# A change to a kernel

A Trainium2 kernel in raw Bass. Each change is traced through the code before it is run; then its result is given, and at the end why.

## The inputs

From the reference program:

~~~python
D_MODEL = 1024
BATCH = 1
SEQ = 1024
DEPTH = 1
CTX_LEN = 256
GRID_W = 64
CHUNK = 64
EPS = 1e-6
GLA_HEADS = 4
GLA_DK = 64
GLA_DV = 128
GLA_INNER = GLA_HEADS * GLA_DV
GLA_RANK = 16
GLA_GATE_NORM = 16.0
SSD_HEADS = 8
SSD_P = 64
SSD_N = 64
SSD_GROUPS = 2
SSD_INNER = SSD_HEADS * SSD_P
SSD_CONV_DIM = SSD_INNER + 2 * SSD_GROUPS * SSD_N
CONV_K = 3
D_MIX = GLA_INNER + SSD_INNER
D_FF = -(-8 * D_MODEL // (3 * 256)) * 256
PROJ_SIZES = (GLA_HEADS * GLA_DK, GLA_HEADS * GLA_DK, GLA_INNER, GLA_INNER, 2 * GLA_RANK,
              SSD_INNER, SSD_CONV_DIM, 2 * SSD_HEADS)
D_IN_PROJ = sum(PROJ_SIZES)
PROJ_SPLITS = tuple(int(s) for s in np.cumsum(PROJ_SIZES)[:-1])
DEPTH_2 = 2
N_META = 16
POOL_WIDTH = D_MODEL // 2
POOL_WINDOWS = (2, 4, 8, 16)
POOL_GROUPS = len(POOL_WINDOWS)
POOL_GROUP_DIM = POOL_WIDTH // POOL_GROUPS
N_HEADS = 8
QK_NOPE_DIM = 64
QK_ROPE_DIM = 32
QK_HEAD_DIM = QK_NOPE_DIM + QK_ROPE_DIM
V_HEAD_DIM = 64
MLA_WIDTH = N_HEADS * V_HEAD_DIM
def setup_inputs(seed=0):
    out = dict(first_inputs(seed))
    for name, value in second_inputs(seed + 1).items():
        if name != "x":
            out[name + "_2"] = value
    return out
def setup_inputs(seed=0):
    import zlib
    import numpy as np
    out = dict(_drawn_inputs(seed))
    spreads = {}
    factors = {'ctx': 2.94,
     'c_ctx': 4.583,
     'conv_b': 5.998,
     'gla_bg_f': 3.611,
     'gla_bg_b': 3.731,
     'meta_tokens_2': 6.7,
     'norm_gain_2': 8.0,
     'pool_scale_2': 8.0,
     'q_a_norm_gain_2': 8.0,
     'kv_a_norm_gain_2': 8.0,
     'w_q_b_2': 3.538,
     'q_norm_gain_2': 8.0,
     'k_norm_gain_2': 8.0}
    for name, (base, spread) in spreads.items():
        noise = np.random.default_rng([zlib.crc32(name.encode()), seed]).standard_normal(out[name].shape)
        drawn = base * np.exp(spread * noise) if base else spread * noise
        out[name] = __import__('jax').numpy.asarray(drawn.astype(out[name].dtype))
    for name, factor in factors.items():
        out[name] = (out[name] * factor).astype(out[name].dtype)
    return out
~~~

## The kernel

This version passes the check below. Parts that the changes do not touch are left out, as marked.

~~~python
import concourse.bass as bass
from concourse import mybir
from contextlib import ExitStack
ALU = mybir.AluOpType
ACT = mybir.ActivationFunctionType
AX = mybir.AxisListType
F32 = mybir.dt.float32
F32R = mybir.dt.float32r
BF16 = mybir.dt.bfloat16
I32 = mybir.dt.int32
NCTX, NLAT, NT = 256, 1024, 1280
NM = 16
L2 = NLAT + NM
NTB = 9
# ... lines 15 to 27 left out
UNITS = {
# ... lines 29 to 45 left out
    for k, nk, c, n in UNITS[name]:
# ... lines 47 to 59 left out
ROWS = {}
# ... lines 61 to 71 left out
    def up(self, *step, by=1):
        self.n += by
        if step:
            self.mark(*step)
        return self.sem, by
    def mark(self, *step):
        assert step not in self.said, step
        self.said.add(step)
        self.at[step] = self.n
# ... lines 81 to 90 left out
        self.engine, self.ins = engine, ins
    def then_inc(self, sem, by):
        if self.ins is not None:
            self.ins.then_inc(sem, by)
        self.engine.last = (sem, self.engine.raised.get(sem.num, 0) + by)
        self.engine.raised[sem.num] = self.engine.last[1]
class Engine:
    def __init__(self, e=None):
        self.e, self.seen, self.raised, self.last = e, {}, {}, None
    def wait_ge(self, sem, v):
        if v > self.seen.get(sem.num, 0):
            self.seen[sem.num] = v
            if self.e is not None:
                self.e.wait_ge(sem, v)
# ... lines 105 to 108 left out
    def matmul(self, out, w, x, start, stop):
        return Issued(self, self.e and self.e.matmul(out, w, x, start=start, stop=stop, skip_group_check=True))
    def transpose(self, out, a, ident):
        return Issued(self, self.e and self.e.transpose(out, a, ident))
    def activation(self, out, a, func, scale=1.0, bias=None):
        e = self.own()
        if bias is None:
            return Issued(self, e and e.activation(out, a, func, scale=scale))
        return Issued(self, e and e.activation(out, a, func, bias=bias, scale=scale))
# ... lines 118 to 157 left out
        self.ins = ins
    def then_inc(self, sem, by):
        if self.ins is not None:
            self.ins.then_inc(sem, by)
class Banks:
    def __init__(self):
        self.of = {}
# ... lines 165 to 167 left out
    def take(self, key, count, *step, n=1, align=1, among=range(8)):
        ring = tuple(among)
        k = self.k.get(ring, 0) % len(ring)
        while k + n > len(ring) or k % align:
            k = (k + 1) % len(ring)
        self.k[ring] = k + n
        b = ring[k]
        self.of[key] = b
        free = [self.leave[b + i] for i in range(n) if self.leave[b + i] is not None]
        for i in range(n):
            self.leave[b + i] = (count, step)
        return b, [c[s] for c, s in free]
class Weights:
    NS, NH = 3, 4
    def __init__(self, S, H, L, land, hi, lo, aps):
        self.S, self.H, self.L, self.land, self.hi, self.lo, self.aps = S, H, L, land, hi, lo, aps
        self.seq, self.half, self.by, self.last, self.count = [], [], {}, {}, 0
# ... lines 185 to 188 left out
    def take(self, key, name, i, raw, count, *step):
        u = self.u
        self.u += 1
        if u == len(self.seq):
            self.seq.append((name, i, raw))
            self.half.append(self.count)
            self.count += not raw
        assert self.seq[u] == (name, i, raw)
        self.last[key] = u
        self.by[u] = (count, step)
        return u
# ... lines 200 to 202 left out
    def staged(self, u):
        k, nk, c, n = self.shape(u)
        return self.S[:, u % self.NS, 0:nk * n]
    def halves(self, u):
        k, nk, c, n = self.shape(u)
        return [x[:, self.half[u] % self.NH, 0:nk * n] for x in (self.H, self.L)]
    def used(self, u):
        count, step = self.by[u]
# ... lines 211 to 216 left out
def sp_weights(e, W, upto):
    while W.sp_u <= min(upto, len(W.seq) - 1):
# ... lines 219 to 221 left out
        k, nk, c, n = UNITS[name][i]
# ... lines 223 to 231 left out
def act_weights(e, W, upto):
    while W.hi_u <= min(upto, len(W.seq) - 1):
        u = W.hi_u
        W.hi_u += 1
        if W.seq[u][2]:
            continue
        e.wait_ge(*W.land[u % W.NS][u])
        v = W.half_before(u)
        if v is not None:
            e.wait_ge(*W.used(v))
        e.copy(W.halves(u)[0], W.staged(u)).then_inc(*W.hi.up(u))
def dve_weights(e, W, upto):
    while W.lo_u <= min(upto, len(W.seq) - 1):
        u = W.lo_u
        W.lo_u += 1
        if W.seq[u][2]:
            if W.seq[u][0] == "wm" and W.seq[u][1] >= 16:
                W.rows(e, W.seq[u][1])
            continue
        hi, lo = W.halves(u)
        v = W.half_before(u)
        if v is not None:
            e.wait_ge(*W.used(v))
# ... lines 255 to 261 stand in the diff
        k1, nk, c, w = UNITS[name][i]
        u = W.take(key, name, i, False, done, "unit", W.u)
# ... lines 264 to 287 stand in the diff
            if 0 <= i - k < n:
                yield k, i - k, i
# ... lines 290 to 297 left out
def mixer(K):
    nc, I, W, bank, psum, C, R, P = K.nc, K.I, K.W, K.bank, K.psum, K.C, K.R, K.P
# ... lines 300 to 306 left out
    with ExitStack() as fk:
        fk.enter_context(nc.sbuf_tensor("below_halves", [128, 23312], F32))
        hh = fk.enter_context(nc.sbuf_tensor("hh", [128, 8, 512], F32R))
        hl = fk.enter_context(nc.sbuf_tensor("hl", [128, 8, 512], F32R))
    with ExitStack() as fk:
        fk.enter_context(nc.sbuf_tensor("below_junk", [128, 14608], F32))
# ... lines 313 to 315 left out
    def cut(x, off, shape):
        n = 1
        for d_ in shape:
            n *= d_
        x = x[:, off:off + n]
        if len(shape) == 2:
            return x.rearrange("p (a b) -> p a b", b=shape[1])
        if len(shape) == 3:
            return x.rearrange("p (a b c) -> p a b c", b=shape[1], c=shape[2])
        if len(shape) == 4:
            return x.rearrange("p (a b c d) -> p a b c d", b=shape[1], c=shape[2], d=shape[3])
        return x
# ... lines 328 to 356 left out
    with ExitStack() as fk:
        fk.enter_context(nc.sbuf_tensor("below_outputs", [128, 16640], F32))
        K.yhl = [[fk.enter_context(nc.sbuf_tensor(f"y{ch}_{n}", [128, 8, 512], F32R)) for n in ("hi", "lo")]
# ... lines 360 to 377 left out
        c0 = ROWS["c"][0]
# ... lines 379 to 383 left out
        c0 = ROWS["c"][0]
# ... lines 385 to 399 left out
        A = smod.act
# ... lines 401 to 416 left out
        D = smod.dve
# ... lines 418 to 437 left out
        todo = [("norm", ch + 1, s) for s in NORM] if ch < 2 else [("conv", *c) for c in CONV]
        heads = 6 if ch else 5
        n = [0]
        def tick():
            n[0] += 1
            k = 1 if ch < 2 else 0 if n[0] <= heads else 2
            out, todo[:k] = todo[:k], []
            return out
# ... lines 446 to 464 left out
    W.rows = late_row
    def pe_root(e, ch):
        N = chunks[ch][2]
        b, free = bank.take(("root", ch), sproj.act, "root", ch)
# ... lines 469 to 473 left out
        T, A, D = sssd.pe, sssd.act, sssd.dve
# ... lines 475 to 495 left out
        T, A, D = sssd.pe, sssd.act, sssd.dve
# ... lines 497 to 513 left out
        T, A, D = sssd.pe, sssd.act, sssd.dve
# ... lines 515 to 534 left out
        T, D, A = sproj.pe, sproj.dve, sproj.act
        pe_root(e, 0)
        for ch, (src, s0, N, base) in enumerate(chunks):
# ... lines 538 to 542 left out
            def rhs(ci, k):
                return hh[:, k, 0:N], hl[:, k, 0:N], D["lo", ch, k]
# ... lines 545 to 583 left out
        T, D, A, G = sproj.pe, sproj.dve, sproj.act, sproj.pool
# ... lines 585 to 621 left out
        for ch, (src, s0, N, base) in enumerate(chunks):
# ... lines 623 to 669 left out
        T, D, A = sproj.pe, sproj.dve, sproj.act
# ... lines 671 to 723 left out
        for ch, (src, s0, N, base) in enumerate(chunks):
# ... lines 725 to 747 left out
        T, D, A, G = sproj.pe, sproj.dve, sproj.act, sproj.pool
# ... lines 749 to 756 left out
        for ch, (src, s0, N, base) in enumerate(chunks):
# ... lines 758 to 788 left out
        T, D = sgla.pe, sgla.dve
# ... lines 790 to 796 left out
        T, A, D = sgla.pe, sgla.act, sgla.dve
# ... lines 798 to 807 left out
        T, A, D, G = sssd.pe, sssd.act, sssd.dve, sssd.pool
# ... lines 809 to 903 left out
        T, A, D = sgla.pe, sgla.act, sgla.dve
# ... lines 905 to 910 left out
        e.activation(w, w, ACT.Exp, scale=-1.0).then_inc(*A.up())
# ... lines 912 to 918 left out
        T, A, D, G = sssd.pe, sssd.act, sssd.dve, sssd.pool
# ... lines 920 to 963 left out
        T, A, D = sgla.pe, sgla.act, sgla.dve
# ... lines 965 to 972 left out
        T, A, D, G = sssd.pe, sssd.act, sssd.dve, sssd.pool
# ... lines 974 to 993 left out
                e.tensor_copy(dst, ps).then_inc(*D.up("st", n))
# ... lines 995 to 999 left out
                e.tensor_tensor(dst, dst, ps, ALU.add).then_inc(*D.up("st", n))
# ... lines 1001 to 1080 left out
        T, A, D, G = sssd.pe, sssd.act, sssd.dve, sssd.pool
# ... lines 1082 to 1110 left out
        D = sssd.dve
# ... lines 1112 to 1122 left out
        T, A, D = sgla.pe, sgla.act, sgla.dve
# ... lines 1124 to 1149 left out
        T, A, D = sgla.pe, sgla.act, sgla.dve
# ... lines 1151 to 1169 left out
        T, A, D = sgla.pe, sgla.act, sgla.dve
# ... lines 1171 to 1203 left out
        lo, s = q4 * 512, n % 2
# ... lines 1205 to 1219 left out
        T, A, D, G = sgla.pe, sgla.act, sgla.dve, sgla.pool
        b, free = bank.take(("yo", j), D, "yo", j, n=2, align=2, among=(4, 5) if j < 4 else (4, 5, 6, 7))
# ... lines 1222 to 1237 left out
        T, A, D = sgla.pe, sgla.act, sgla.dve
# ... lines 1239 to 1247 left out
        T, A, D = sgla.pe, sgla.act, sgla.dve
# ... lines 1249 to 1258 left out
        T, A, D = sgla.pe, sgla.act, sgla.dve
        b, free = bank.take(("turn", j), D, "out", j, among=(6, 7) if j < 4 else (2, 3))
# ... lines 1261 to 1271 left out
        (hi, lo), y = out_halves(j)
        e.wait_ge(*sgla.pe["turn", j])
        e.activation(hi, y, ACT.Copy, scale=P["glan"]).then_inc(*sgla.act.up("out", j))
    def dve_out(e, j):
        (hi, lo), y = out_halves(j)
# ... lines 1277 to 1292 left out
        T, A, D, G = sgla.pe, sgla.act, sgla.dve, sgla.pool
# ... lines 1294 to 1325 left out
        T, A, D, G = sgla.pe, sgla.act, sgla.dve, sgla.pool
# ... lines 1327 to 1340 left out
        T, A, D, G = sgla.pe, sgla.act, sgla.dve, sgla.pool
# ... lines 1342 to 1360 left out
        T, A, D, G = sgla.pe, sgla.act, sgla.dve, sgla.pool
# ... lines 1362 to 1403 left out
        T, A, D, G = sgla.pe, sgla.act, sgla.dve, sgla.pool
# ... lines 1405 to 1421 left out
        D = sgla.dve
# ... lines 1423 to 1425 left out
        for c, last in ((ogd[0], 2), (ogd[1], 3)):
# ... lines 1427 to 1430 left out
        for c, last in ((ogd[0], 6), (ogd[1], 7)):
# ... lines 1432 to 1468 left out
class Norm:
    def __init__(self, key, st, x, N, A, dst, sq4, rs, ready, nch=1, have=False, kt=8, dim=1024, free=(),
                 late=(), by_two=None):
        self.by_two = by_two
        self.key, self.st, self.x, self.N, self.A, self.dst, self.sq4, self.rs = key, st, x, N, A, dst, sq4, rs
        self.ready, self.nch, self.have, self.kt, self.dim, self.free, self.late = ready, nch, have, kt, dim, free, late
    def squares(self):
        return [("sq", self, j) for j in range(self.kt // 2)]
    def scales(self):
        return [("sc", self, k) for k in range(self.kt)]
    def steps(self, *gaps):
        a, b, c = gaps or (0, 0, 0)
        out = [("load", self.key, 0)]
        if not self.have:
            out += a * GAP + self.squares() + b * GAP + [("root", self, 0)] + c * GAP + [("rec", self, 0)]
        return out + self.scales()
def pe_norm(e, n, bank, psum, ones):
    T, A, D = n.st.pe, n.st.act, n.st.dve
    w = n.N // n.nch
    for c in range(n.nch):
        b, free = bank.take(("root", n.key, c), A, "root", n.key, c)
# ... lines 1490 to 1494 left out
def act_norm(e, what, n, k, bank, psum, eps):
    T, A, D = n.st.pe, n.st.act, n.st.dve
# ... lines 1497 to 1503 left out
    if what == "root":
        w = n.N // n.nch
        for c in range(n.nch):
            e.wait_ge(*T["root", n.key, c])
            e.activation(n.rs[:, c * w:(c + 1) * w], psum[:, bank.of["root", n.key, c], 0:w], ACT.Sqrt,
                         scale=1.0 / n.dim, bias=eps).then_inc(*A.up("root", n.key, c))
def dve_norm(e, what, n, k):
    T, A, D = n.st.pe, n.st.act, n.st.dve
# ... lines 1512 to 1517 left out
    elif what == "rec":
        for c in range(n.nch):
            e.wait_ge(*A["root", n.key, c])
        e.reciprocal(n.rs, n.rs).then_inc(*D.up("rec", n.key))
    elif what == "sc":
        for c, s in (*n.ready, *n.late):
            e.wait_ge(*c[s])
        if not n.have:
            e.wait_ge(*D["rec", n.key])
        e.scalar_tensor_tensor(n.dst[:, k], n.x[:, k], n.A[:, k:k + 1], n.rs, ALU.mult, ALU.mult).then_inc(
            *D.up("sc", n.key, k))
# ... lines 1529 to 1543 stand in the diff
    else:
# ... lines 1545 to 1551 stand in the diff
    if h.B is None:
        e.tensor_tensor(h.lo[:, k], h.src[:, k], hi, ALU.subtract).then_inc(*D.up("lo", h.key, k))
    else:
        e.scalar_tensor_tensor(h.lo[:, k], h.src[:, k], h.B[:, k:k + 1], hi, ALU.add, ALU.subtract).then_inc(
            *D.up("lo", h.key, k))
class Beside:
    def __init__(self, run):
        self.todo, self.run = [], run
    def tick(self, n=1):
        for _ in range(n):
            if self.todo:
                self.run(self.todo.pop(0))
    def flush(self):
        self.tick(len(self.todo))
def blocks(K):
    nc, I, W, bank, psum, C, R, P = K.nc, K.I, K.W, K.bank, K.psum, K.C, K.R, K.P
# ... lines 1568 to 1571 left out
    U, HT, HC = 4160, 520, 260
# ... lines 1573 to 1582 left out
    sout, sffn, slay = K.sout, K.sffn, K.slay
# ... lines 1584 to 1594 left out
    def y_half(ch, k):
        hi, lo = K.yhl[ch]
        ready = K.sgla.dve["out", 4 * ch + 3] if k < 4 else K.h_ssd[ch](k - 4)
        return hi[:, k], lo[:, k], ready
    def residual(key, st, ch, col, dst, sq4, ready, free, by_two=None):
# ... lines 1600 to 1616 left out
    n_pre = [Norm(("pre", ch), sout, xc, 512, aff[:, 3, :], nx[ch], sqf if ch else v(0, 4, 512), rs2[:, 0:512],
                  last_of(sout, ("post", ch)),
                  free=[(sout.pe, ("root", ("post", 1), 0))] if ch else [(K.sgla.dve, ("lo", ("y", 1), 3))],
# ... lines 1620 to 1626 stand in the diff
                      [(sout.pe, ("root", ("pre", 1), 0))])
    n_in = [Norm(("in", 0, 0), sffn, w0, HT, P["ng2_0"], w0, v(8, 4, HT, off=1024), rsl[:, 0:HT],
                 [(wld, ("w", 0))], nch=2, free=[(sffn.pe, ("root", ("end", 0), 0))])]
    h_in = [Halves(("in", 0, 0), sffn, v(4, 8, HT, dt=F32R), v(0, 8, HT, dt=F32R), w0,
                   lambda k: [(sffn.dve, ("sc", ("in", 0, 0), k))], [(sffn.pe, (("wu", 1, 21), 0))])]
    n_end1 = residual("end", sffn, 1, 4, w1, v(7, 4, 512), [*DOWN[1], (xld, ("r", 1))],
# ... lines 1633 to 1638 left out
    FFN0 = [("xload", ("x", 1), 0)] + n_post[1][1] + n_pre[1].steps() + [("angles", 0, 0)]
    FFN1 = [("xload", ("r", 0), 0)] + n_end0[1] + n_in[0].steps() + [("xload", ("r", 1), 0)]
# ... lines 1641 to 1659 stand in the diff
                dve_half(e, h, k)
    def step_of(q, e):
# ... lines 1662 to 1702 left out
    def pe_out(e, bs):
        for ch in range(2):
            for m in range(8):
                pe_gemm(e, W, bank, psum, ("wo", ch, m), "wo", [m], lambda ci, k: y_half(ch, k), 1, 512, sout.pe, sout.act,
                        among=range(8) if ch else (0, 1))
                bs.todo += OUT1[m] if ch else OUT0[m]
                bs.flush()
    def act_out(e, bs):
        T, A, D = sout.pe, sout.act, sout.dve
        for ch in range(2):
            for m in range(8):
                key = ("wo", ch, m)
                act_weights(e, W, W.last[key] + 2)
                e.wait_ge(*T[key, 0])
# ... lines 1717 to 1730 stand in the diff
        e.dma_start(XR[:, :, 0:NM], I["metaT"].rearrange("(k p) t -> p k t", p=128)).then_inc(
            *metad.up("in", by=16))
        bs.todo += [("store", ("post", 0), 0)]
        bs.flush()
    def dve_angles(e):
        D = sout.dve
# ... lines 1737 to 1740 left out
        e.tensor_tensor(pf, pf, P["padd"], ALU.add).then_inc(*D.up())
# ... lines 1742 to 1759 left out
    def pe_ffn(e, bs, ch, mid):
        T, A, D = sffn.pe, sffn.act, sffn.dve
        h = hf[ch]
        for part, (k0, nk) in enumerate(PARTS):
# ... lines 1764 to 1770 left out
            if part == 2:
                mid()
# ... lines 1773 to 1779 stand in the diff
        for part, (k0, nk) in enumerate(PARTS):
            for k in range(nk):
# ... lines 1782 to 1792 left out
                if k == 0 and part:
                    e.wait_ge(*T[("wd", ch, part - 1, 7), 0])
                elif k == 0 and ch:
                    e.wait_ge(*T["half"])
                e.wait_ge(*D[("wu", ch, m), 0])
# ... lines 1798 to 1801 left out
            for m in range(8):
                key = ("wd", ch, part, m)
                act_weights(e, W, W.last[key] + 2)
# ... lines 1805 to 1811 stand in the diff
            for k in range(nk):
                m = k0 + k
# ... lines 1814 to 1818 left out
                e.wait_ge(*T[("wu", ch, m), 0])
                e.tensor_tensor(g, g, psum[:, bank.of[("wu", ch, m), 0], :], ALU.mult).then_inc(
# ... lines 1821 to 1826 left out
            for m in range(8):
                key = ("wd", ch, part, m)
                dve_weights(e, W, W.last[key] + 2)
                if part:
# ... lines 1831 to 1833 left out
                    else:
# ... lines 1835 to 1848 stand in the diff
            e.wait_ge(*xst["post", 0])
            e.wait_ge(*sout.dve["sc", ("pre", 0), 7])
            e.dma_start(xc, XT[:, :, 512:1024]).then_inc(*xld.up(*n, by=16))
        elif what == "xload" and n == ("r", 0):
            e.wait_ge(*xst["post", 1])
            e.wait_ge(*sout.dve["sc", ("pre", 1), 7])
            e.dma_start(xc, XR[:, :, NM:NM + 512]).then_inc(*xld.up(*n, by=16))
        elif what == "xload":
            e.wait_ge(*xst["end", 0])
            e.dma_start(xc, XR[:, :, NM + 512:L2]).then_inc(*xld.up(*n, by=16))
# ... lines 1859 to 1880 left out
        m.upl, m.oT, m.cqk, m.krow = v(8, 4, L2), v(o_, 4, L2), v(cr0, 8, L2), ar[0:32, (3, 1)[l] * U:(3, 1)[l] * U + L2]
        m.wx = v((1, 5)[l], 8, HT)
        m.h2, m.l2 = v(4, 8, HT, dt=F32R), v((0, 6)[l], 8, HT, dt=F32R)
        m.pa, m.sq = v(o_, 2, L2), ar[:, o_ * U + 2 * L2:o_ * U + 2 * L2 + 1280]
# ... lines 1885 to 1890 left out
        free = NTB * 520
# ... lines 1892 to 1904 left out
        m.yh, m.yl, m.mgd = v(kr0, 8, HT, dt=F32R), v(cr0, 8, HT, dt=F32R), v(7, 8, HT)
# ... lines 1906 to 1908 left out
    M = [lay(0), lay(1)]
    S0, S1 = slay
    n_in1 = [Norm(("next", 1, 0), S0, M[0].wg[1], HT, P["ng2_1"], M[0].wg[1], M[0].ring, rsl[:, 0:HT], [(wld, ("next", 1, 0))],
                  nch=2, free=[]),
             Norm(("next", 1, 1), S1, M[1].wx, HT, P["ng2_1"], M[1].wx, v(7, 4, HT), rsl[:, HT:2 * HT],
                  [(wld, ("next", 1, 1))], nch=2, free=[(S0.dve, ("lo", ("mg", 0, 1), 7)), (S0.act, ("hi", ("mg", 0, 1), 7))])]
    h_first = [h_in[0], Halves(("next", 1, 0), S0, M[0].hg, M[0].lg, M[0].wg[1],
                               lambda k: [(S0.dve, ("sc", ("next", 1, 0), k))],
                               [(S0.pe, (("gate", 0, 1, 7, 1), 1))])]
# ... lines 1918 to 1925 stand in the diff
        for k0, kt, dim, g in ((0, 6, 768, f"qa_{l}"), (6, 2, 256, f"kva_{l}")):
            x = M[l].cqk[:, k0:k0 + kt, hs]
# ... lines 1928 to 1932 left out
    LORA = [[n_lora(l, half) for half in range(2)] for l in range(2)]
# ... lines 1934 to 1936 left out
    h_again = [[Halves(("again", l, half), slay[l], M[l].hg, M[l].lg, M[l].wg[half],
                       lambda k, l=l, half=half: [(slay[l].dve, ("sc", ("again", l, half), k))],
                       [(slay[l].pe, ("s", HALF))] if half == 0 else [(slay[l].pe, (("gate", l, 0, 7, 1), 1))])
# ... lines 1940 to 1946 stand in the diff
    def layer_load(e, n):
        what, l, half = n
        S, m = slay[l], M[l]
        stored_before(e, l, 8 * half if what == "next" and l == 1 else None)
        if n == ("next", 1, 0):
            e.wait_ge(*S0.act["hi", ("again", 0, 1), 7])
            e.wait_ge(*S0.dve["lo", ("again", 0, 1), 7])
            e.dma_start(M[0].wg[1], XR[:, :, 0:HT]).then_inc(*wld.up(*n, by=16))
# ... lines 1955 to 1969 left out
    def before_lay(l):
        if l == 0:
            return [(sffn.pe, "end")]
        return [(S0.pe, "end"), (S0.act, "end"), (S0.dve, "end")]
# ... lines 1974 to 1994 stand in the diff
        T, A, D = slay[l].pe, slay[l].act, slay[l].dve
        bs.todo += LAYER[l]
        m = M[l]
        for half in range(2):
            h = h_first[l] if half == 0 else h_second[l]
            def rhs(ci, k):
# ... lines 2001 to 2007 stand in the diff
        T.mark("in", l)
        b, free = bank.take(("krt", l), D, "krt")
        for f in free:
            e.wait_ge(*f)
        e.wait_ge(*A[("kr", l, 1), 1])
# ... lines 2013 to 2017 left out
        T, A, D = slay[l].pe, slay[l].act, slay[l].dve
# ... lines 2019 to 2022 left out
        for half in range(2):
# ... lines 2024 to 2037 left out
        T, A, D = slay[l].pe, slay[l].act, slay[l].dve
        bs.todo += LAYER[l]
        for half in range(2):
# ... lines 2041 to 2051 left out
    def pool_step(e, l, g, d, k):
        S, m = slay[l], M[l]
        G = S.pool
        src = m.upl[:, g, :] if k == 0 else m.pa[:, (k - 1) % 2, :]
# ... lines 2056 to 2065 left out
    def pool_end(e, l, g, wnd):
        S, m = slay[l], M[l]
        D, G = S.dve, S.pool
        u, src, other = m.upl[:, g, :], m.pa[:, g % 2, :], m.pa[:, (g + 1) % 2, 0:wnd]
# ... lines 2070 to 2072 left out
        e.scalar_tensor_tensor(u[:, wnd:L2], src[:, wnd:L2], 1.0 / wnd, u[:, wnd:L2], ALU.mult,
                               ALU.subtract).then_inc(*D.up("mixed", g))
    PAIRS = ((4, 5), (6, 7), (0, 1), (2, 3))
    ITEMS = [(pr, h, i) for pr, (a, b_) in enumerate(PAIRS) for j in range(NTB) for h, i in ((a, j), (b_, NTB - 1 - j))]
    NI, PER = len(ITEMS), 2 * NTB
    SCORE_BANKS, TURN_BANKS, SUM_BANKS = (0, 1, 2, 3), (4, 5), (6, 7)
# ... lines 2079 to 2082 left out
    def after_qk(l):
        return n_again[l][0].steps() + h_again[l][0].steps()
# ... lines 2085 to 2094 stand in the diff
                    b, free = bank.take(("kv", l, t, g), D, "v", t, g)
                    for f in free:
                        e.wait_ge(*f)
                    if t == 0:
                        e.wait_ge(*wkd[l])
                        for half in range(2):
                            for k0, kt, gn in ((0, 6, f"qa_{l}"), (6, 2, f"kva_{l}")):
                                e.wait_ge(*D["sc", (gn, half), kt - 1])
# ... lines 2103 to 2120 left out
            else:
                X = m.qt[0:n, t % 2]
                e.wait_ge(*D["x", t])
                for c in range(4):
                    b, free = bank.take(("xT", l, t, c), A, "xT", t, c)
                    for f in free:
                        e.wait_ge(*f)
# ... lines 2128 to 2146 stand in the diff
            if s == 0:
                beside_pairs(bs, r)
            pr, h, i = ITEMS[it]
            n, J = rows_of(i), i * 128 + rows_of(i)
            if s == 0:
# ... lines 2152 to 2155 left out
                for c in range(nb):
                    w = min(512, J - c * 512)
# ... lines 2158 to 2163 stand in the diff
                    b, free = bank.take(("pt", l, it, hb), D if hb else A, "pt", it, hb, among=TURN_BANKS)
                    for f in free:
# ... lines 2166 to 2195 left out
    def act_att(e, bs, l):
        S, m = slay[l], M[l]
        T, A, D, G = S.pe, S.act, S.dve, S.pool
        e.wait_ge(*T["krt"])
        for half in range(2):
            e.wait_ge(*T["root", (f"kva_{l}", half), 1])
        for s, t, r in stages(NTB, 2):
# ... lines 2203 to 2224 left out
            else:
                if t == 0:
                    e.wait_ge(*D["gains"])
                for c in range(4):
                    e.wait_ge(*T["xT", t, c])
                    src = psum[0:96, bank.of["xT", l, t, c], :].rearrange("p (h x) -> p h x", x=128)[:, :, 0:n]
                    if c < 2:
                        e.copy(m.qT[:, c * 4:c * 4 + 4, tk], src).then_inc(*A.up("xT", t, c))
                    else:
# ... lines 2234 to 2246 stand in the diff
                beside_pairs(bs, r)
            pr, h, i = ITEMS[it]
            n, J = rows_of(i), i * 128 + rows_of(i)
            if s == 0:
                b, nb = bank.of["s", l, it], (J + 511) // 512
                e.wait_ge(*D["max", it])
                if it >= 2:
# ... lines 2254 to 2259 stand in the diff
                if it >= 3:
                    e.wait_ge(*T["pv", it - 3])
# ... lines 2262 to 2275 left out
    def dve_att(e, bs, l):
        S, m = slay[l], M[l]
        T, A, D, G = S.pe, S.act, S.dve, S.pool
# ... lines 2279 to 2294 left out
        e.tensor_tensor(krt[:, :, 16:32], t1[:, :, 16:32], t2[:, :, 0:16], ALU.add).then_inc(*D.up("kr"))
# ... lines 2296 to 2301 left out
        for t in range(NTB):
# ... lines 2303 to 2336 left out
            e.tensor_tensor(X[:, 0:8, 64:96], r1, r2, ALU.add).then_inc(*D.up("x", t))
            bs.tick(2)
# ... lines 2339 to 2345 stand in the diff
            pr, h, i = ITEMS[it]
            n, J = rows_of(i), i * 128 + rows_of(i)
            if s == 0:
                b, nb = bank.of["s", l, it], (J + 511) // 512
# ... lines 2350 to 2355 stand in the diff
                if it >= 3:
# ... lines 2357 to 2368 left out
    def pool_att(e, bs, l):
        S, m = slay[l], M[l]
        T, A, D, G = S.pe, S.act, S.dve, S.pool
# ... lines 2372 to 2389 left out
    def beside2(l, half):
        out = []
# ... lines 2392 to 2398 stand in the diff
            return h_again[l][1].steps()
        return h_first[1].steps() if l == 0 else []
    def pe_lay2(e, bs, l, half):
        S, m = slay[l], M[l]
        T, A, D = S.pe, S.act, S.dve
        h = h_again[l][half]
        def cut(x, k, ci):
            return x[:, k, ci * HC:(ci + 1) * HC]
        def rhs(ci, k):
            return cut(m.hg, k, ci), cut(m.lg, k, ci), h(k)
# ... lines 2409 to 2422 left out
        bs.todo += beside3(l, half)
# ... lines 2424 to 2430 stand in the diff
        S, m = slay[l], M[l]
        T, A, D = S.pe, S.act, S.dve
# ... lines 2433 to 2438 left out
        for z, u0, o in ZG:
            for k in range(4):
                key = ("z", l, half, z, k)
                act_weights(e, W, W.last[key] + 2)
                for ci in range(2):
# ... lines 2444 to 2446 left out
                    e.activation(m.gb[:, gn % 4, :], psum[:, bank.of[key, ci], 0:HC], ACT.Silu).then_inc(*A.up(key, ci))
                    gn += 1
                for ci in range(2):
                    cs = slice(ci * HC, (ci + 1) * HC)
                    e.wait_ge(*D["yg", l, half, z, k, ci])
                    e.copy(m.yh[:, o + k, cs], m.gb[:, (gn - 2 + ci) % 4, :]).then_inc(*A.up("yh", l, half, z, k, ci))
                bs.tick()
        for k in range(8):
# ... lines 2455 to 2460 stand in the diff
                        e.wait_ge(*D[("up", l, half, k - 1, 1), ci])
                    e.activation(m.gcs[:, z, ci, :], psum[:, bank.of[key, ci], 0:HC], ACT.Sigmoid).then_inc(
                        *A.up(key, ci))
                bs.tick()
# ... lines 2465 to 2471 stand in the diff
            bs.tick()
# ... lines 2473 to 2475 left out
    def dve_lay2(e, bs, l, half):
        S, m = slay[l], M[l]
        T, A, D = S.pe, S.act, S.dve
# ... lines 2479 to 2483 left out
        for z, u0, o in ZG:
            src = m.oT if z else m.upl
            for k in range(4):
                key = ("z", l, half, z, k)
                dve_weights(e, W, W.last[key] + 2)
                for ci in range(2):
# ... lines 2490 to 2492 left out
                    e.tensor_tensor(g, g, src[:, k, ts], ALU.mult).then_inc(*D.up("yg", l, half, z, k, ci))
                for ci in range(2):
                    cs = slice(ci * HC, (ci + 1) * HC)
                    e.wait_ge(*A["yh", l, half, z, k, ci])
                    e.tensor_tensor(m.yl[:, o + k, cs], m.gb[:, (gn + ci) % 4, :], m.yh[:, o + k, cs].bitcast(F32),
                                    ALU.subtract).then_inc(*D.up("yl", l, half, z, k, ci))
# ... lines 2499 to 2501 left out
        for k in range(8):
# ... lines 2503 to 2508 stand in the diff
                    g, cs = m.gcs[:, z, ci, :], slice(ci * HC, (ci + 1) * HC)
                    e.wait_ge(*T[key, ci])
                    e.wait_ge(*A[("gate", l, half, k, z), ci])
                    if z == 0:
                        e.tensor_tensor(g, g, psum[:, bank.of[key, ci], 0:HC], ALU.mult).then_inc(*D.up(key, ci))
                    else:
                        e.tensor_tensor(g, g, psum[:, bank.of[key, ci], 0:HC], ALU.mult).then_inc(*D.up())
# ... lines 2516 to 2522 stand in the diff
            dve_weights(e, W, W.last[key] + 2)
# ... lines 2524 to 2533 left out
    def pool_lay2(e, bs, l, half):
        S, m = slay[l], M[l]
        T, A, D = S.pe, S.act, S.dve
# ... lines 2537 to 2616 left out
def build(nc, I, OUT, stop=0):
# ... lines 2618 to 2624 left out
    with ExitStack() as root:
# ... lines 2626 to 2630 left out
        def sb(name, shape, dt=F32):
            return root.enter_context(nc.sbuf_tensor(name, shape, dt))
# ... lines 2633 to 2788 left out
~~~

## The check

Each version is built for the chip and then run in the instruction-level simulator with its race detector on. The run must end, and the outputs must be finite and agree with the reference within bounds. A version can fail by a data race, a semaphore race, a deadlock, NaN or inf, wrong values, a read of memory that it has not written, or a refusal by the build. The simulator fills memory that was never written with NaN and refuses most reads of bytes that still belong to an earlier tile.

## Change 1, to the kernel above

~~~diff
--- before.py
+++ after.py
@@ -255,7 +255,7 @@
         e.wait_ge(*W.land[u % W.NS][u])
         e.wait_ge(*W.hi[u])
         e.tensor_tensor(lo, W.staged(u), hi.bitcast(F32), ALU.subtract).then_inc(*W.lo.up(u))
-def pe_gemm(e, W, bank, psum, key, name, units, rhs, nch, N, done, count, M=128, among=range(8)):
+def pe_gemm(e, W, bank, psum, key, name, units, rhs, nch, N, done, count, M=128, among=range(8), each=False, cuts=None):
     bs = [bank.take((key, ci), count, key, ci, among=among) for ci in range(nch)]
     k0 = UNITS[name][units[0]][0]
     for n, i in enumerate(units):
@@ -264,24 +264,31 @@
         wh, wl = [x.rearrange("p (k n) -> p k n", k=nk) for x in W.halves(u)]
         e.wait_ge(*W.hi[u])
         e.wait_ge(*W.lo[u])
-        for ci, (b, free) in enumerate(bs):
-            o = psum[0:M, b, 0:N]
-            if n == 0:
-                for f in free:
-                    e.wait_ge(*f)
-            for k in range(nk):
-                xh, xl, *ready = rhs(ci, k1 - k0 + k)
-                for r in ready:
-                    e.wait_ge(*r)
-                e.matmul(o, wh[:, k, :], xh, n == 0 and k == 0, False)
-                e.matmul(o, wh[:, k, :], xl, False, False)
-                ins = e.matmul(o, wl[:, k, :], xh, False, n == len(units) - 1 and k == nk - 1)
-            if ci < nch - 1:
-                ins.then_inc(*done.up())
-            else:
-                ins.then_inc(*done.up("unit", u))
-            if n == len(units) - 1:
-                done.mark(key, ci)
+        for ka, kb in zip(cuts or (0, nk), (cuts or (0, nk))[1:]):
+            for ci, (b, free) in enumerate(bs):
+                o = psum[0:M, b, 0:N]
+                if n == 0 and ka == 0:
+                    for f in free:
+                        e.wait_ge(*f)
+                for k in range(ka, kb):
+                    xh, xl, *ready = rhs(ci, k1 - k0 + k)
+                    for r in ready:
+                        e.wait_ge(*r)
+                    e.matmul(o, wh[:, k, :], xh, n == 0 and k == 0, False)
+                    e.matmul(o, wh[:, k, :], xl, False, False)
+                    ins = e.matmul(o, wl[:, k, :], xh, False, n == len(units) - 1 and k == nk - 1)
+                    if each and ci == nch - 1 and k < nk - 1:
+                        ins.then_inc(*done.up("row", key, k))
+                if kb < nk:
+                    continue
+                if ci < nch - 1:
+                    ins.then_inc(*done.up())
+                else:
+                    ins.then_inc(*done.up("unit", u))
+                if n == len(units) - 1:
+                    done.mark(key, ci)
+                    if each and ci == nch - 1:
+                        done.mark("row", key, nk - 1)
 def stages(n, s):
     for i in range(n + s - 1):
         for k in range(s):
@@ -1529,15 +1536,15 @@
 GAP = [("gap", None, 0)]
 class Halves:
     def __init__(self, key, st, hi, lo, src, ready, free, B=None):
-        self.key, self.st, self.hi, self.lo, self.src, self.ready, self.free, self.B = (
-            key, st, hi, lo, src, ready, free, B)
+        self.key, self.st, self.hi, self.lo, self.src, self.ready, self.B = key, st, hi, lo, src, ready, B
+        self.room = free if callable(free) else lambda k: free
     def steps(self):
         return [("half", self, k) for k in range(8)]
     def __call__(self, k):
         return self.st.dve["lo", self.key, k]
 def act_half(e, h, k):
     A = h.st.act
-    for c, s in (*h.ready(k), *h.free):
+    for c, s in (*h.ready(k), *h.room(k)):
         e.wait_ge(*c[s])
     if h.B is None:
         e.copy(h.hi[:, k], h.src[:, k]).then_inc(*A.up("hi", h.key, k))
@@ -1545,7 +1552,7 @@
         e.activation(h.hi[:, k], h.src[:, k], ACT.Identity, bias=h.B[:, k:k + 1]).then_inc(*A.up("hi", h.key, k))
 def dve_half(e, h, k):
     A, D = h.st.act, h.st.dve
-    for c, s in (*h.ready(k), *h.free):
+    for c, s in (*h.ready(k), *h.room(k)):
         e.wait_ge(*c[s])
     e.wait_ge(*A["hi", h.key, k])
     hi = h.hi[:, k].bitcast(F32)
@@ -1620,7 +1627,7 @@
                   by_two=pair_of(sout, ("post", ch)), late=[(sout.act, ("sq", ("pre", ch), 3))])
              for ch in range(2)]
     hf = [Halves(f"f{ch}", sout, fh, fl, nx[ch], lambda k, ch=ch: [(sout.dve, ("sc", ("pre", ch), k))],
-                 [(sout.pe, (("wo", 1, 7), 0))] if ch == 0 else [(sffn.pe, (("wu", 0, 21), 0))],
+                 [(sout.pe, (("wo", 0, 7), 0))] if ch == 0 else [(sffn.pe, (("wu", 0, 21), 0))],
                  B=mod[:, 24:32]) for ch in range(2)]
     DOWN = [[(sffn.dve, (("wd", ch, 2, 7), 0))] for ch in range(2)]
     n_end0 = residual("end", sffn, 0, 4, xc, sqf, [*DOWN[0], (xld, ("r", 0))],
@@ -1641,19 +1648,21 @@
     LAY0 = [("wmeta", 0, 0), ("root", n_end1[0], 0)] + 2 * GAP + [("rec", n_end1[0], 0)]
     LAY0 += added(n_end1[0], "end", 1, w1, n_in[1]) + 4 * GAP + [("root", n_in[1], 0), ("rec", n_in[1], 0)]
     LAY0 += n_in[1].scales()
-    END1 = [x for s in n_end1[0].squares() for x in (*GAP, s)]
+    sq = n_end1[0].squares()
+    END1 = [sq[0], sq[1], sq[2], *GAP, *GAP, *GAP, sq[3]]
     OUT1 = [[("root", n_post[0][0], 0), ("rec", n_post[0][0], 0)]]
     OUT1[0] += added(n_post[0][0], "post", 0, xc, n_pre[0])[0:2]
     OUT1 += [added(n_post[0][0], "post", 0, xc, n_pre[0])[a:b] for a, b in ((2, 7), (7, 14), (14, 21))]
-    OUT1 += [[], [("root", n_pre[0], 0), ("rec", n_pre[0], 0)], n_pre[0].scales(), []]
+    sc, hv = n_pre[0].scales(), hf[0].steps()
+    OUT1 += [[], [("root", n_pre[0], 0), ("rec", n_pre[0], 0)], sc[0:4], [x for k in range(4) for x in (hv[k], sc[4 + k])] + hv[4:]]
     OUT0 = [[] for m in range(8)]
     for m in range(6):
         OUT0[m] += [("output", "turn", m + 2)] * (m >= 2) + [("output", "product", m + 4)] * (m < 4)
     for m in range(4):
         OUT0[1 + m].append(("half", K.h_ssd[1], m))
         OUT0[(5, 5, 6, 7)[m]].append(n_post[0][0].squares()[m])
-    def half_now(e, q, h):
-        for k in range(8):
+    def half_now(e, q, h, k0=0, k1=8):
+        for k in range(k0, k1):
             if q == "act":
                 act_half(e, h, k)
             if q == "dve":
@@ -1717,14 +1726,12 @@
                 e.copy(yc[ch][:, m], psum[:, bank.of[key, 0], :]).then_inc(*A.up(key, 0))
                 bs.todo += OUT1[m] if ch else OUT0[m]
                 bs.flush()
-        half_now(e, "act", hf[0])
     def dve_out(e, bs):
         for ch in range(2):
             for m in range(8):
                 dve_weights(e, W, W.last["wo", ch, m] + 2)
                 bs.todo += OUT1[m] if ch else OUT0[m]
                 bs.flush()
-        half_now(e, "dve", hf[0])
     def pool_out(e, bs):
         e.wait_ge(*K.sgla.pe["turn", 7])
         e.dma_start(xc, XT[:, :, 0:512]).then_inc(*xld.up("x", 0, by=16))
@@ -1773,7 +1780,7 @@
             for m in range(8):
                 pe_gemm(e, W, bank, psum, ("wd", ch, part, m), "wd", [part * 8 + m],
                         lambda ci, k_: (uh[:, k_], ul[:, k_], D["ul", ch, k0 + k_]), 1, 512, T, A if part == 0 else D)
-                bs.tick()
+                bs.tick(2 if part == 2 else 1)
         T.mark("end" if ch else "half")
     def act_ffn(e, bs, ch, mid):
         T, A, D = sffn.pe, sffn.act, sffn.dve
@@ -1805,7 +1812,7 @@
                 if part == 0:
                     e.wait_ge(*T[key, 0])
                     e.copy(yc[ch][:, m], psum[:, bank.of[key, 0], :]).then_inc(*A.up(key, 0))
-                bs.tick()
+                bs.tick(2 if part == 2 else 1)
     def dve_ffn(e, bs, ch, mid):
         T, A, D = sffn.pe, sffn.act, sffn.dve
         for part, (k0, nk) in enumerate(PARTS):
@@ -1835,14 +1842,13 @@
                         e.wait_ge(*D[("wd", ch, 1, m), 0])
                     e.tensor_tensor(yc[ch][:, m], yc[ch][:, m], psum[:, bank.of[key, 0], :], ALU.add).then_inc(
                         *D.up(key, 0))
-                bs.tick()
+                bs.tick(2 if part == 2 else 1)
     def ffn(q, f, e, bs):
         for ch in range(2):
             bs.todo += FFN1 if ch else FFN0
             def mid():
                 bs.flush()
-                half_now(e, q, h_in[0] if ch else hf[1])
-                bs.todo += END1 if ch else []
+                bs.todo += (h_in[0] if ch else hf[1]).steps() + (END1 if ch else [])
             f(e, bs, ch, mid)
     def pool_moves(e, what, n):
         if what == "xload" and n == ("x", 1):
@@ -1918,8 +1924,8 @@
     h_second = [Halves(("in", l, 1), slay[l], M[l].h2, M[l].l2, M[l].wx,
                        (lambda k: [(sffn.dve, ("sc", ("in", 0, 1), k))]) if l == 0 else
                        (lambda k: [(S1.dve, ("sc", ("next", 1, 1), k))]),
-                       [(slay[l].pe, (("kr", l, 0), 1))]) for l in range(2)]
-    LAYER = [LAY0, n_in1[1].steps(7, 4, 0)]
+                       lambda k, l=l: [(slay[l].pe, ("row", ("kr", l, 0), k))]) for l in range(2)]
+    LAYER = [LAY0, n_in1[1].steps(9, 6, 0)]
     def n_lora(l, half):
         hs = slice(half * HT, (half + 1) * HT)
         out = []
@@ -1940,7 +1946,8 @@
                 for half in range(2)] for l in range(2)]
     h_mg = [[Halves(("mg", l, half), slay[l], M[l].yh, M[l].yl, M[l].mgd,
                     lambda k, l=l, half=half: [(slay[l].dve, (("up", l, half, k, 1), 1))],
-                    [(slay[l].pe, (("up", l, half, 7, 1), 1))]) for half in range(2)] for l in range(2)]
+                    lambda k, l=l, half=half: [(slay[l].pe, (("up", l, half, 7, k // 4), 1))])
+             for half in range(2)] for l in range(2)]
     POOLS = [[s for g, wnd in enumerate((2, 4, 8, 16)) for s in
               [("poolstep", (l, g, 1 << k, k), 0) for k in range(g + 1)] + [("poolend", (l, g, wnd), 0)]]
              for l in range(2)]
@@ -1974,21 +1981,26 @@
     def gemm1(l, half):
         return ([(("c", l, half, m), 8 + m) for m in range(8)] + [(("u", l, half, m), m) for m in range(4)] +
                 [(("kr", l, half), 0)])
+    def lora_steps(l, half):
+        q_, kv_ = LORA[l][half]
+        out = q_.squares() + kv_.squares() + 4 * GAP + [("root", q_, 0), ("root", kv_, 0)]
+        return out + [("rec", q_, 0), ("rec", kv_, 0)] + q_.scales() + kv_.scales()
     def rounds(l, half, e, bs, q, do):
         for n, (key, i) in enumerate(gemm1(l, half)):
+            if (n, half, q) == (12, 0, "act"):
+                half_now(e, q, h_second[l])
             do(key, i)
             if n == 7:
                 if q == "act":
                     slay[l].act.mark("tail", l, half)
+            if (n, half) == (7, 1):
+                bs.todo += lora_steps(l, 1)
             bs.tick(4)
-            if n == 7:
-                q_, kv_ = LORA[l][half]
-                bs.todo += q_.squares() + kv_.squares() + 2 * GAP + [("root", q_, 0), ("root", kv_, 0)]
-                bs.todo += [("rec", q_, 0), ("rec", kv_, 0)] + q_.scales() + kv_.scales()
         if half == 0:
-            while any(s[0] == "sc" and s[1].key in (("in", 0, 1), ("next", 1, 1)) for s in bs.todo):
-                bs.tick()
-            half_now(e, q, h_second[l])
+            assert not any(s[0] == "sc" and s[1].key in (("in", 0, 1), ("next", 1, 1)) for s in bs.todo)
+            if q != "act":
+                half_now(e, q, h_second[l])
+            bs.todo += lora_steps(l, 0)
         else:
             bs.flush()
     def pe_lay1(e, bs, l):
@@ -2001,7 +2013,7 @@
                 return h.hi[:, k, ci * HC:(ci + 1) * HC], h.lo[:, k, ci * HC:(ci + 1) * HC], h(k)
             def do(key, i):
                 if key[0] == "kr":
-                    pe_gemm(e, W, bank, psum, key, f"wk_{l}", [i], rhs, 2, HC, T, A, M=32)
+                    pe_gemm(e, W, bank, psum, key, f"wk_{l}", [i], rhs, 2, HC, T, A, M=32, each=True)
                 else:
                     pe_gemm(e, W, bank, psum, key, f"w2_{l}", [i], rhs, 2, HC, T, A)
             rounds(l, half, e, bs, "pe", do)
@@ -2085,10 +2097,37 @@
     def beside_pairs(bs, r):
         if r > HALF + 4:
             bs.tick()
+    PG_COLS = ((0, 348), (348, 694), (694, L2))
+    def pe_pg(e, l, groups):
+        S, m = slay[l], M[l]
+        T, A, D = S.pe, S.act, S.dve
+        if groups[0] == 0:
+            u = W.take(("pg", l), f"pg_{l}", 0, True, T, "pgu")
+            e.wait_ge(*W.land[u % W.NS][u])
+        wp = W.staged(W.last["pg", l]).rearrange("p (g n) -> p g n", g=4)
+        for g in groups:
+            e.wait_ge(*D["mixed", g])
+            for c, (c0, c1) in enumerate(PG_COLS):
+                b, free = bank.take(("pg", l, g, c), A, "pg", g, c, among=range(8) if g < 2 else SUM_BANKS)
+                for f in free:
+                    e.wait_ge(*f)
+                e.matmul(psum[:, b, 0:c1 - c0], wp[:, g, :], m.upl[:, g, c0:c1], True, True).then_inc(*T.up("pg", g, c))
+        if groups[-1] == 3:
+            T.mark("pgu")
+    def act_pg(e, l, groups):
+        S, m = slay[l], M[l]
+        T, A = S.pe, S.act
+        for g in groups:
+            for c, (c0, c1) in enumerate(PG_COLS):
+                e.wait_ge(*T["pg", g, c])
+                e.activation(m.upl[:, g, c0:c1], psum[:, bank.of["pg", l, g, c], 0:c1 - c0], ACT.Copy,
+                             scale=P[f"ps_{l}"][:, g:g + 1]).then_inc(*A.up("pg", g, c))
     def pe_att(e, bs, l):
         S, m = slay[l], M[l]
         T, A, D, G = S.pe, S.act, S.dve, S.pool
         for s, t, r in stages(NTB, 2):
+            if (s, t) == (1, NTB - 1):
+                pe_pg(e, l, (0,))
             n, tk = rows_of(t), slice(t * 128, t * 128 + rows_of(t))
             if s == 0:
                 for g in range(2):
@@ -2128,19 +2167,9 @@
                     for h in range(4):
                         ins = e.transpose(psum[0:96, b, h * 128:h * 128 + n], X[:, c * 4 + h, :], C["ident"][0:n, 0:n])
                     ins.then_inc(*T.up("xT", t, c))
+        pe_pg(e, l, (1,))
         T.mark("qkv", l)
         bs.flush()
-        u = W.take(("pg", l), f"pg_{l}", 0, True, T, "pgu")
-        wp = W.staged(u).rearrange("p (g n) -> p g n", g=4)
-        e.wait_ge(*W.land[u % W.NS][u])
-        for g in range(4):
-            e.wait_ge(*D["mixed", g])
-            for c, (c0, c1) in enumerate(((0, 348), (348, 694), (694, L2))):
-                b, free = bank.take(("pg", l, g, c), A, "pg", g, c)
-                for f in free:
-                    e.wait_ge(*f)
-                e.matmul(psum[:, b, 0:c1 - c0], wp[:, g, :], m.upl[:, g, c0:c1], True, True).then_inc(*T.up("pg", g, c))
-        T.mark("pgu")
         bs.todo += after_qk(l)
         e.wait_ge(*A["xT", NTB - 1, 3])
         for s, it, r in stages(NI, 4):
@@ -2158,6 +2187,8 @@
                     e.matmul(psum[0:n, b + c, 0:w], m.qT[:, h, i * 128:i * 128 + n], m.kT[h // 4][:, h % 4, c * 512:c * 512 + w],
                              True, c < nb - 1)
                 e.matmul(psum[0:n, b + nb - 1, w - n:w], IDB[:, 0:n], NEGS[:, 0:n], False, True).then_inc(*T.up("s", it))
+                if it == 1:
+                    pe_pg(e, l, (2, 3))
             elif s == 1:
                 e.wait_ge(*A["p", it])
                 for hb, blocks_ in enumerate(turns_of(i)):
@@ -2234,13 +2265,7 @@
                         e.activation(m.kT[c - 2][:, :, tk], src, ACT.Copy, scale=m.kcol).then_inc(*A.up("xT", t, c))
         bs.flush()
         e.wait_ge(*T["qkv", l])
-        act_weights(e, W, W.last["pg", l] + 2)
-        for g in range(4):
-            for c, (c0, c1) in enumerate(((0, 348), (348, 694), (694, L2))):
-                e.wait_ge(*T["pg", g, c])
-                e.activation(m.upl[:, g, c0:c1], psum[:, bank.of["pg", l, g, c], 0:c1 - c0], ACT.Copy,
-                             scale=P[f"ps_{l}"][:, g:g + 1]).then_inc(*A.up("pg", g, c))
-        act_weights(e, W, W.last["pg", l] + 4)
+        act_pg(e, l, (0, 1))
         bs.todo += after_qk(l)
         for s, it, r in stages(NI, 4):
             if s == 0:
@@ -2254,6 +2279,10 @@
                     e.wait_ge(*T["turned", it - 2])
                 e.activation(m.pm[0:n, it % 2, 0:J], psum[0:n, b:b + nb, :].rearrange("p a b -> p (a b)")[:, 0:J],
                              ACT.Exp, bias=m.nmx[0:n, it % 4:it % 4 + 1]).then_inc(*A.up("p", it))
+                if it == 1:
+                    act_pg(e, l, (2, 3))
+                if it == PER:
+                    act_weights(e, W, W.last["pg", l] + 4)
             elif s == 1:
                 b = bank.of["pt", l, it, 0]
                 e.wait_ge(*T["pt", it, 0])
@@ -2339,7 +2368,6 @@
         bs.flush()
         bs.todo += after_qk(l)
         e.wait_ge(*T["qkv", l])
-        dve_weights(e, W, W.last["pg", l] + 4)
         for s, it, r in stages(NI, 4):
             if s == 0:
                 beside_pairs(bs, r)
@@ -2350,6 +2378,8 @@
                 e.wait_ge(*T["s", it])
                 e.tensor_reduce(m.nmx[0:n, it % 4:it % 4 + 1], psum[0:n, b:b + nb, :].rearrange("p a b -> p (a b)")[:, 0:J],
                                 ALU.max, negate=True).then_inc(*D.up("max", it))
+                if it == PER:
+                    dve_weights(e, W, W.last["pg", l] + 4)
             elif s == 1 and 4 <= i < 8:
                 w = (i - 3) * 128
                 e.wait_ge(*T["pt", it, 1])
@@ -2392,7 +2422,7 @@
         if half == 0:
             out += n_again[l][1].steps()
         elif l == 0:
-            out += n_in1[0].steps(0, 1, 0)
+            out += n_in1[0].steps(8, 6, 4)
         return out
     def beside3(l, half):
         if half == 0:
@@ -2424,7 +2454,7 @@
         g = h_mg[l][half]
         for k in range(8):
             pe_gemm(e, W, bank, psum, ("wo2", l, half, k), f"wo_{l}", [k],
-                    lambda ci, k_: (cut(m.yh, k_, ci), cut(m.yl, k_, ci), g(k_)), 2, HC, T, D)
+                    lambda ci, k_: (cut(m.yh, k_, ci), cut(m.yl, k_, ci), g(k_)), 2, HC, T, D, cuts=(0, 4, 8) if k == 0 else None)
             bs.tick()
         bs.flush()
     def act_lay2(e, bs, l, half):
@@ -2455,6 +2485,8 @@
             for z in range(2):
                 key = ("gate", l, half, k, z)
                 act_weights(e, W, W.last[key] + 2)
+                if (k, z) == (7, 1):
+                    half_now(e, "act", h_mg[l][half], 0, 4)
                 for ci in range(2):
                     e.wait_ge(*T[key, ci])
                     if k:
@@ -2465,7 +2497,7 @@
                 act_weights(e, W, W.last["up", l, half, k, z] + 2)
                 bs.tick()
         bs.flush()
-        half_now(e, "act", h_mg[l][half])
+        half_now(e, "act", h_mg[l][half], 4)
         bs.todo += beside3(l, half)
         for k in range(8):
             act_weights(e, W, W.last["wo2", l, half, k] + 2)
@@ -2503,6 +2535,8 @@
             for z in range(2):
                 dve_weights(e, W, W.last["gate", l, half, k, z] + 2)
                 bs.tick()
+                if (k, z) == (7, 1):
+                    half_now(e, "dve", h_mg[l][half], 0, 4)
                 key = ("up", l, half, k, z)
                 dve_weights(e, W, W.last[key] + 2)
                 for ci in range(2):
@@ -2516,7 +2550,7 @@
                         e.tensor_tensor(m.mgd[:, k, cs], m.gcs[:, 0, ci, :], g, ALU.add).then_inc(*D.up(key, ci))
                 bs.tick()
         bs.flush()
-        half_now(e, "dve", h_mg[l][half])
+        half_now(e, "dve", h_mg[l][half], 4)
         bs.todo += beside3(l, half)
         for k in range(8):
             key = ("wo2", l, half, k)
~~~

### Trace

1. The diff, hunk by hunk.
 - `pe_gemm`: `each` adds PE increments per k row; `cuts` splits the k loop across the `ci` chains.
 - `Halves`: `free` becomes `room(k)`; `act_half` and `dve_half` use it.
 - `hf[0]`: waits `("wo", 0, 7)` instead of `("wo", 1, 7)`; its halves move from the end of `act_out`/`dve_out` into `OUT1[7]`.
 - `END1`, `mid`, `bs.tick(2 if part == 2 else 1)`: halves become queued steps in the last down part.
 - `h_second`: waits PE row k of `kr`. `LAYER[1]` has more gaps. `h_mg` waits `(("up", l, half, 7, k // 4), 1)`.
 - `rounds`: ScalarE halves move before item 12; the LORA steps move.
 - `pe_pg`/`act_pg`: the pool projection is split into group 0 (before the last transposes), group 1 (after them) and groups 2, 3 (after score item 1). Banks are the ring `range(8)` for g < 2, else 6, 7.
 - `act_weights`/`dve_weights` for `pg` + 4 move to `it == PER`. `beside2` has more gaps.
 - `pe_lay2`: `cuts=(0, 4, 8)` for k == 0; four `h_mg` halves move into the (7, 1) gate/up step.

2. `pe_gemm` with `each`. For `kr`, nch = 2. Chain ci = 0 issues all its k and increments once; chain ci = 1 increments after k = 0, 1, ..., nk - 2, then `done.up("unit", u)`, whose count also serves row nk - 1. Does row k cover both chains' reads of row k? Chain 0 was issued wholly before, and the Trainium skill's tensor engine page says MATMULs complete in program order. It does. Names are distinct by key, so `assert step not in self.said` holds.

3. `cuts=(0, 4, 8)`. Trips are ka = 0: ci 0 k 0-3, ci 1 k 0-3; then ka = 4: ci 0 k 4-7, ci 1 k 4-7. Start is only at n == 0 and k == 0. The two chains hold different banks from consecutive takes, so one start flag cannot clear the other's written bits. `if kb < nk: continue` skips only the mark. This closes.

4. `hf[0]` in `OUT1[7]`. The list is hv0, sc4, hv1, sc5, hv2, sc6, hv3, sc7, hv4..hv7, with sc0..sc3 in `OUT1[6]`. Each hv[k] follows sc[k]. Does the weaker free wait let ScalarE overwrite something `wo` chunk 1 reads? In `act_out`, the flush of `OUT1[7]` follows `e.wait_ge(*T[key, 0])` for ("wo", 1, 7), and VectorE waits `A["hi", h.key, k]`. The stronger order is still there.

5. Last down part. Chunk 1 queues 8 halves + 7 of `END1` = 15 items against 8 × 2 = 16 ticks. sq0 and sq1 fall at m = 4, sq2 at m = 5, sq3 (index 14) at m = 7. If pair j needs columns 2j and 2j + 1, sq2 needs m = 5 and sq3 needs m = 7; VectorE adds those before its tick, so neither waits ahead. The `by_two` list itself is left out.

6. `rounds`, half 0. ScalarE meets `half_now` before `do` of item 12, so it has had 12 × 4 = 48 ticks. `LAY0` is 5 + the `added` list (the slices in `OUT1` reach 21) + 4 + 2 + 8 = about 40. The root is behind it. PE's `kr` needs its weight halves, which `act_weights(..., W.last[key] + 2)` at item 11 would have made, as such calls do elsewhere; that `do` is left out. No cycle is seen.

7. `h_mg`. Rows 0-3 wait on ("up", ..., 7, 0) and rows 4-7 on ("up", ..., 7, 1). ScalarE takes rows 0-3 before the gate (7, 1) evacuation; VectorE does its part before its up (7, 1) product. PE's gate (7, 1) needs no `mgd` row. Row 3 of `mgd` was finished at up k = 3. This closes on `h.ready(k)`, provided up (7, 1) does not read rows 0-3 of the same bytes; which bytes it reads is left out.

8. The pool projection, PE side. `stages(9, 2)` ends with i = 8: (0, 8), (1, 7), then i = 9: (1, 8). At (1, 8) PE runs `pe_pg(e, l, (0,))`, then the transposes of t = 8, leaves the loop, and runs `pe_pg(e, l, (1,))`, then `T.mark("qkv", l)`. Could `D["mixed", 0]` block for ever? VectorE's t = 8 needs only PE results already issued, and its `bs.flush()` precedes its wait on `qkv`. No cycle there on the printed lines.

9. The banks of that sequence. All takes use `tuple(range(8))`, one ring with align 1: pg0 uses `among=range(8) if g < 2`, xT uses the default. With s the ring position at pg0:
 - pg (0, 0), (0, 1), (0, 2): s, s+1, s+2;
 - xT (8, 0..3): s+3, s+4, s+5, s+6;
 - pg (1, 0): s+7;
 - pg (1, 1): s+8, the bank of pg (0, 0);
 - pg (1, 2): s+9, the bank of pg (0, 1).
 No other take lies between: stage 0 does not recur after i = 8. For s = 0 the banks are 0, 1, 2, then 3-6, then 7, 0, 1.

10. What does pg (1, 1) wait for? `self.leave[b + i] = (count, step)` was set by pg (0, 0) to (A, ("pg", 0, 0)). `for f in free: e.wait_ge(*f)` therefore makes PE wait for ScalarE's `A.up("pg", 0, 0)` before the matmul of pg (1, 1).

11. Where does ScalarE raise it? Only in `act_pg`. The order in `act_att` is: xT copies to t = 8, `bs.flush()`, `e.wait_ge(*T["qkv", l])`, `act_pg(e, l, (0, 1))`. `T.mark("qkv", l)` records `self.at[step] = self.n` after `pe_pg(e, l, (1,))`. With n = v after the last transpose, pg (1, 0), (1, 1), (1, 2) bring it to v+3, so `qkv` means T >= v+3.

12. The states: PE has raised v+1 with pg (1, 0) and stands before pg (1, 1). ScalarE stands at T >= v+3. PE needs A["pg", 0, 0], which lies behind that wait. Could another ScalarE instruction satisfy the count? `A` is one chain and the value is the one reached by that very evacuation, issued later on the same in-order queue. Could `seen` drop the wait? `if v > self.seen.get(sem.num, 0)` drops only values waited for already, and this one is new for both engines. Before the change `T.mark("qkv", l)` stood ahead of all pg takes, so ScalarE was released first.

13. VectorE also stands at `e.wait_ge(*T["qkv", l])` and nothing printed releases PE. The cycle holds for every engine speed and first arises at l = 0.

14. Remaining places. Groups 2, 3 use banks 6, 7 after score item 1: six takes, each third one waiting on the ScalarE evacuation. ScalarE runs `act_pg(e, l, (2, 3))` after its p of item 1, which needs only score 1 and the maximum of 1. That part would have run. The later weight calls at `it == PER` have the `pgu` mark well before them.

15. Weighing. The bookkeeping edits in steps 2 to 7 show no fault on the printed lines. The wrap of the eight-bank ring in step 9, against the `qkv` mark now placed after group 1, gives a cycle PE -> ScalarE -> PE in the first layer's attention, certain on every schedule. The forecast is a deadlock.

Verdict before the run: it deadlocks (chance of passing: 4 in 100).

### Result

The version deadlocked.

~~~text
DeadlockException: Deadlock detected!
simulate(): machine quiescent with 19 timeline(s) still parked — deadlock:
  Core 0: PE waits for ACT, ACT waits for PE.
  Core 0: PE is stuck at I-8429 (Matmult, kernel.py:110): layer0_act (Sem131) is 175 and must be >= 176. ACT I-23985 (Activation, kernel.py:116) would add 1, but comes 1 instruction after I-23984, where ACT is stuck; 349 more instructions would add to it.
  Core 0: ACT is stuck at I-23984 (EventSemaphore, just before kernel.py:116): layer0_pe (Sem130) is 152 and must be >= 154. PE I-8429 (Matmult, kernel.py:110) would add 1, but PE is stuck at it; 461 more instructions would add to it.
  Core 0: PL is stuck at I-35788 (DMACopy, kernel.py:155): layer0_pe (Sem130) is 152 and must be >= 282. PE I-8429 (Matmult, kernel.py:110) would add 1, but PE is stuck at it; 461 more instructions would add to it.
  Core 0: SP is stuck at I-36604 (DMACopy, kernel.py:155): layer0_pe (Sem130) is 152 and must be >= 162. PE I-8429 (Matmult, kernel.py:110) would add 1, but PE is stuck at it; 461 more instructions would add to it.
  Core 0: DVE is stuck at I-31137 (EventSemaphore, just before kernel.py:147): layer0_pe (Sem130) is 152 and must be >
~~~

## Trying a fix

Step 12 found it. PE at 152 is v+1, stuck on pg (1, 1), needing 176 from ACT at 175; ACT's 154 is the v+3 `qkv` mark. The DVE line is cut. A repair must place `T.mark("qkv", l)` before group 1.

~~~diff
--- before.py
+++ after.py
@@ -2168,6 +2168,6 @@
                         ins = e.transpose(psum[0:96, b, h * 128:h * 128 + n], X[:, c * 4 + h, :], C["ident"][0:n, 0:n])
                     ins.then_inc(*T.up("xT", t, c))
+        T.mark("qkv", l)
         pe_pg(e, l, (1,))
-        T.mark("qkv", l)
         bs.flush()
         bs.todo += after_qk(l)
~~~

`qkv` becomes 151, already reached, so ScalarE can evacuate group 0 while PE stands before pg (1, 1). Group 1 keeps its place and its ring. The mark again stands ahead of those takes, as in the passing kernel, so it still covers the transposes. Groups 2 and 3 show no such cycle. The risk is a fault in the second lay phase or layer 1, which this run never reached. Chance of passing: 86 in 100.

The patched version passed the check.

The run confirms that moving the mark frees both engines, in the simulator; the patched version was not run on a chip. The patch cures the fault and keeps group 1 and its ring where the change put them; it only lowers the count that the `qkv` waits ask for. The "must" of the try is too strong: on the printed lines, `act_att` with `act_pg` for group 0 ahead of the `qkv` wait would break the cycle as well, but that was not run. The other hunks passed together, none tested alone.

## Why change 1 failed

The deciding rule comes from the code: a wait must not need a count that the other engine raises only behind a wait for something the first engine has yet to issue. Before the change the mark stood ahead of every pg take, which kept these lines safe. A chip would hang too, since each engine runs its own stream and the Trainium skill's page on debugging hangs names unsatisfiable semaphore waits as a cause.

The trace in hindsight. The trace's forecast was right, and steps 9 to 12 decided it. Step 3 is false in "skips only the mark": `continue` also skips the increments after it, which chain 0 and chain 1 then make in the last piece, so the step's conclusion stands. Step 14 is false in "each third one waiting on the ScalarE evacuation": with two banks and six takes, the third to sixth each wait for the evacuation two takes earlier, four in all, and the first two wait on earlier tenants. Its "That part would have run" was not shown by the failing run. The patched version keeps that code, so its pass settles groups 2 and 3 in the simulator. It also settles the provisos of steps 5, 6 and 7, which rested on left-out lines, as far as the simulator goes.

To carry over. When products taken from a bank ring move ahead of a mark that releases their evacuating engine, count the takes until the ring wraps, and check that the evacuation of the reused bank does not sit behind a wait for that later mark.
